# A change to a kernel

A Trainium2 kernel in raw Bass. Each change is traced through the code before it is run; then its result is given, and at the end why.

## The inputs

From the reference program:

~~~python
D_MODEL = 1024
BATCH = 1
SEQ = 512
DEPTH = 1
POOL_WINDOWS = (2, 4, 8, 16)
N_POOL_GROUPS = len(POOL_WINDOWS)
POOL_WIDTH = D_MODEL
POOL_GROUP = POOL_WIDTH // N_POOL_GROUPS
HEAD_DIM = 64
N_Q_HEADS = D_MODEL // HEAD_DIM
N_KV_HEADS = 2
GQA_GROUP = N_Q_HEADS // N_KV_HEADS
WINDOW = 128
BLOCK = 128
ROPE_DIM = HEAD_DIM // 4
ROPE_THETA = 500000.0
Q_WIDTH = N_Q_HEADS * HEAD_DIM
KV_WIDTH = N_KV_HEADS * HEAD_DIM
D_FF = 2816
CONV_WIDTH = 3
EPS = 1e-6
IN_WIDTH = POOL_WIDTH + Q_WIDTH + 2 * KV_WIDTH + 2 * D_MODEL
N_META = 16
GRID_W = 64
DN_HEADS = 4
DN_HEAD_DIM = 128
DN_WIDTH = DN_HEADS * DN_HEAD_DIM
DN_CHUNK = 64
CONV_W = 5
AT_Q_HEADS = 8
AT_KV_HEADS = 2
AT_HEAD_DIM = 64
AT_WIDTH = AT_Q_HEADS * AT_HEAD_DIM
AT_KV_WIDTH = AT_KV_HEADS * AT_HEAD_DIM
Q_BLOCK = 128
ROPE_THETA_2 = 10000.0
ROPE_AXIS_DIM = AT_HEAD_DIM // 2
D_FF_2 = 4 * D_MODEL
MIX_WIDTH = DN_WIDTH + AT_WIDTH
IN_COLS = 4 * DN_WIDTH + 4 * DN_HEADS + AT_WIDTH + 2 * AT_KV_WIDTH
def setup_inputs(seed=0):
    out = dict(first_inputs(seed))
    for name, value in second_inputs(seed + 1).items():
        if name != "x":
            out[name + "_2"] = value
    return out
def setup_inputs(seed=0):
    import zlib
    import numpy as np
    out = dict(_drawn_inputs(seed))
    spreads = {}
    factors = {'q_norm': 8.0,
     'k_norm': 8.0,
     'sinks': 53.69,
     'conv_b': 3.098,
     'dn_out_norm_2': 11.736,
     'q_norm_2': 24.29,
     'k_norm_2': 24.654,
     'norm_mix_pre_2': 2.869,
     'norm_mix_post_2': 4.116,
     'norm_mlp_pre_2': 15.132,
     'norm_mlp_post_2': 57.929}
    for name, (base, spread) in spreads.items():
        noise = np.random.default_rng([zlib.crc32(name.encode()), seed]).standard_normal(out[name].shape)
        drawn = base * np.exp(spread * noise) if base else spread * noise
        out[name] = __import__('jax').numpy.asarray(drawn.astype(out[name].dtype))
    for name, factor in factors.items():
        out[name] = (out[name] * factor).astype(out[name].dtype)
    return out
~~~

## The kernel

This version passes the check below. Parts that the changes do not touch are left out, as marked.

~~~python
from contextlib import ExitStack
import concourse.bass as bass
import numpy as np
from concourse import mybir
P = 128
F32 = mybir.dt.float32
F32R = mybir.dt.float32r
I32 = mybir.dt.int32
ALU = mybir.AluOpType
ACT = mybir.ActivationFunctionType
AX = mybir.AxisListType.X
T = 512
META = 16
L = META + T
HALF = L // 2
D = 1024
KT = D // P
EPS = 1e-6
FF = 2816
FT = FF // P
FF2 = 4 * D
FT2 = FF2 // P
# ... lines 23 to 35 left out
U_DOWN2 = U_UP2 + FT2
# ... lines 37 to 86 left out
def wait(eng, sem, value):
    if isinstance(value, int) and value <= 0:
        return
    eng.wait_ge(sem, value)
# ... lines 91 to 98 left out
def build(nc, w_stream, w_ba, x_t, vec, cst, cst1, cst2, pos, out):
    ctx = ExitStack()
    with ctx:
# ... lines 102 to 105 left out
        ps = ctx.enter_context(nc.psum_tensor("ps", [P, 8, 512], F32))
        raw = [sb(f"raw{i}", [P, 8, P]) for i in range(2)]
        w_hi = [sb(f"w_hi{i}", [P, 8, P], F32R) for i in range(4)]
        w_lo = [sb(f"w_lo{i}", [P, 8, P], F32R) for i in range(4)]
        xT = sb("xT", [P, KT, L])
# ... lines 111 to 118 left out
        g_hi = sb("g_hi", [P, 4, T], F32R)
        g_lo = sb("g_lo", [P, 4, T], F32R)
# ... lines 121 to 123 left out
        AC = 23700
        with nc.sbuf_tensor("arena_r", [P, AC], F32R) as arena_r:
            pass
        arena = sb("arena", [P, AC])
        def cst_ap(name, w=P, at=0):
            return C[:, COFF[name] + at:COFF[name] + at + w]
        def vcol(name, i=0):
            return V[:, VOFF[name] + i:VOFF[name] + i + 1]
# ... lines 132 to 161 left out
        ar.at = mid + 8 * T
# ... lines 163 to 169 left out
        n_sq = nrm(2, L)
        n_h = nrm(2, L)
        n_rs = arena[:, AC - 5 * L:AC - 4 * L]
        n_ri = arena[:, AC - 6 * L:AC - 5 * L]
# ... lines 174 to 194 left out
        ar.at = p4
# ... lines 196 to 223 left out
        F2 = arena[:, 0:8 * T].rearrange("p (a b) -> p a b", b=T)
# ... lines 225 to 231 left out
        split_done = [sem(f"split_done{i}") for i in range(4)]
# ... lines 233 to 251 left out
        S = {n: sem(n) for n in names}
# ... lines 253 to 255 left out
        def rounds(u, i=0):
            return u // 4 + i + 1
# ... lines 258 to 261 left out
        def product(eng, u, i=0):
            eng.wait_ge(unit_done[u % 4], rounds(u, i))
        def rep(eng, n, body, first=1):
            for i in range(min(first, n)):
                body(i)
            if n > first:
                with eng.Fori(first, n, 1) as i:
                    body(i)
        def ds(i, n=1):
            return slice(i, i + n) if isinstance(i, int) else bass.ds(i, n)
# ... lines 272 to 275 left out
        def q32(b):
            return slice(32 * b, 32 * b + 32)
        def half(d, second):
            return slice(64, 128) if bool(d) != bool(second) else slice(0, 64)
# ... lines 280 to 288 left out
        def lev_act(name, g, n=0):
            return LEV_ACT[name] + g * (4 if name in ("Y5", "X5") else 1) + n
        def lev_dve(name, g=0, n=0):
            return LEV_DVE[name] + g * (2 if name == "Y5" else 1) + n
        Xc, Yc = [BE, AL], [AL, BE]
        ROT1 = [(m + 8 if m < 8 else m - 8) if m < 16 else m for m in range(32)]
        ROT2 = [(m + 16) % 32 for m in range(32)]
        REAL = slice(META, L)
        halves = [slice(0, HALF), slice(HALF, L)]
        block = ctx.enter_context(nc.Block())
        @block.sync
        def _(sp):
            sp.dma_start(xT[:, 0:4, :], x_t[:, 0:4, :]).then_inc(S["x_loaded0"], 16)
            def load(i):
                for j in range(4):
                    if j >= 2:
                        sp.wait_ge(split_done[j - 2], i + 1)
                    elif not isinstance(i, int) or i > 0:
                        sp.wait_ge(split_done[j + 2], i)
                    sp.dma_start(raw[j % 2][:].rearrange("p a b -> p (a b)"),
                                 w_stream[ds(4 * i + j), :, :].rearrange("a p n -> p (a n)")
                                 ).then_inc(raw_ready[j % 2], 16)
                    if isinstance(i, int) and i == 0:
                        if j == 0:
                            sp.dma_start(xT[:, 4:8, :], x_t[:, 4:8, :]).then_inc(S["x_loaded1"], 16)
                        if j == 1:
                            sp.dma_start(C[:], cst).then_inc(S["c_loaded"], 16)
                if isinstance(i, int) and i == 0:
                    sp.dma_start(band[:], cst1).then_inc(S["misc_loaded"], 16)
                    sp.dma_start(posi, pos).then_inc(S["misc_loaded"], 16)
            N_FIRST = U_UP // 4 + 2
            rep(sp, N_FIRST, load)
            sp.wait_ge(S["x_ready"], 1)
            sp.dma_start(arena[:, p4 + 2 * L + 640:p4 + 4 * L + 640], cst2).then_inc(S["c2_loaded"], 16)
            sp.dma_start(wba32, w_ba).then_inc(S["ba_loaded"], 16)
            with sp.Fori(N_FIRST, N_UNITS // 4, 1) as i:
                load(i)
            for f in range(KT):
                if f >= 4:
                    sp.wait_ge(S["x_ready"], 24 + f - 3)
                else:
                    sp.wait_ge(S["x_pool"], f + 1)
                sp.dma_start(out[:, f, :], xT[:, f, REAL]).then_inc(S["out_done"], 16)
            sp.wait_ge(S["out_done"], 16 * KT)
        @block.gpsimd
        def _(pool):
            def split(i, held=None):
                for j in range(4):
                    if held == j:
                        pool.wait_ge(S["h_ready"], parts_before(3) if j == 3 else parts_before(4))
                    pool.wait_ge(raw_ready[j % 2], 16 * (2 * i + j // 2 + 1))
                    if not isinstance(i, int) or i > 0:
# ... lines 341 to 343 left out
                    else:
                        pool.nop(nofuse=True)
                        pool.wait_ge(S["ones_ready"], 1)
                        if isinstance(i, int) and i == 0 and j == 1:
                            pool.wait_ge(S["h_ready"], KT)
                        pool.tensor_scalar(w_hi[j][:], raw[j % 2][:], 1.0, 1.0, ALU.mult, ALU.mult).then_inc(S["pool_step"], 1)
                        if isinstance(i, int) and i == 0:
                            pool.wait_ge(S["pool_step"], j + 1)
                        else:
                            pool.wait_ge(S["pool_step"], 4 * i + (j + 1 - 4 * (HIGH_ROUNDS - 1)))
                    pool.tensor_tensor(w_lo[j][:], raw[j % 2][:], w_hi[j][:], ALU.subtract).then_inc(split_done[j], 1)
            n0, n = U_DN2 // 4 + 2, U_OUT2 // 4 + 1
            rep(pool, U_UP // 4, split, HIGH_ROUNDS)
            split(U_UP // 4, 3)
            with pool.Fori(U_UP // 4 + 1, U_DN2 // 4 - 1, 1) as i:
                split(i)
            split(U_DN2 // 4 - 1, 0)
            with pool.Fori(U_DN2 // 4, n0, 1) as i:
                split(i)
# ... lines 363 to 405 left out
            for st in range(NB):
                for d in range(2):
                    blk = blk_at(st, d)
                    wait(pool, s_done[d], 2 * st)
                    pool.tensor_tensor(KDt[:, d, :, :], ktok[:, blk, :, :],
                                       KDB[:, blk, 4 * d:4 * d + 4].unsqueeze(2).to_broadcast([P, 4, P]), ALU.mult
                                       ).then_inc(kdt_ready[d], 1)
                if st < 3:
                    queries(st + 1)
            n = U_OUT2 // 4 + 1
            with pool.Fori(n, N_UNITS // 4, 1) as i:
                split(i)
            for f in range(4):
                pool.wait_ge(S["f2_ready"], f + 2)
                pool.tensor_tensor(xT[:, f, REAL], xT[:, f, REAL], arena[:, f * T:(f + 1) * T], ALU.add).then_inc(S["x_pool"], 1)
        @block.scalar
        def _(act):
            step = Steps(act, S["act_step"])
            def a(o, i, f, **kw):
                return nc.scalar.activation(o, i, f, **kw)
            def square(n, f, src, cols):
                wait(act, S["sq_used"], 8 * n + f - 1)
                a(n_sq[:, f % 2, 0:cols], src, ACT.Square).then_inc(S["sq_ready"], 1)
# ... lines 429 to 434 left out
            def root(n, src, w):
                if n == 0:
                    act.wait_ge(S["sum_done"], 1)
                else:
                    act.wait_ge(S["sq_used"], 8 * (n + 1))
                inverse_root(src, w(n_rs), w(n_ri), 1.0 / D, vcol("eps"), S["rs_ready"])
            def first(x):
# ... lines 442 to 449 left out
            for p in range(2):
                act.wait_ge(S[f"x_loaded{p}"], 16)
                act.wait_ge(S["v_loaded"], 16)
                for f in range(4 * p, 4 * p + 4):
                    a(h_hi5[:, f, :], xT[:, f, REAL], ACT.Copy, scale=vcol("attn_norm", f)).then_inc(S["hi_ready"], 1)
                for f in range(4 * p, 4 * p + 4):
                    a(SQ[:, f, :], xT[:, f, REAL], ACT.Square).then_inc(S["sq_ready"], 1)
            def weight_high(u):
                act.wait_ge(raw_ready[u % 2], 16 * (u // 2 + 1))
                act.wait_ge(unit_done[u % 4], u // 4)
                a(w_hi[u % 4][:], raw[u % 2][:], ACT.Copy).then_inc(S["w_high"], 1)
# ... lines 461 to 467 left out
            a(rope_c, ab, ACT.Sin, scale=-1.0, bias=vcol("half_pi")).then_inc(S["rope_ready"], 1)
# ... lines 469 to 471 left out
            def qk_in(t, n, u, gain):
                act.wait_ge(S["in_scaled"], t + 1 if t == 0 else t + 2)
                wait(act, S["qk_side"], t - 1)
                wait(act, S["qk_dve"], t - 1)
# ... lines 476 to 501 left out
            def pooled_out(k):
                product(act, U_PM + k)
                for j in range(4):
                    a(U[:, 4 * k + j, REAL], ps[:, 4 + j, :], ACT.Copy, scale=vcol("pool_scale", 4 * k + j)).then_inc(S["pm_read"], 1)
            def gate(i):
# ... lines 507 to 512 left out
                if i < 8:
                    a(GA[:, i, :], ps[:, i % 2, :], ACT.Tanh, scale=0.5, bias=vcol("b_gate", 8 + i)).then_inc(S["tile_read"], 1)
                else:
                    wait(act, S["gp_done"], i - 9)
                    a(tg[:, i % 2, :], ps[:, i % 2, :], ACT.Tanh, scale=0.5, bias=vcol("b_gate", i - 8)).then_inc(S["tile_read"], 1)
# ... lines 518 to 702 left out
            for n in range(NB):
                for d in range(2):
                    act.wait_ge(S["d_done"], 2 * n + d + 1)
                    wait(act, S["qd_ready"], 2 * n + d - 3)
# ... lines 707 to 754 left out
            for st in range(NB):
                for d in range(2):
                    for j in range(2):
                        act.wait_ge(vn_done[d], 2 * st + j + 1)
                        if j == 0:
                            wait(act, o_done[d], st)
                        a(VN[:, d, 2 * j:2 * j + 2, :], heads(4 * d + j)[:, 0:2, :], ACT.Copy).then_inc(vn_ready[d], 1)
                wait(act, S["z_done"], st)
# ... lines 763 to 771 left out
            for h in range(4):
                a(head_sq[h], OD[:, h, :], ACT.Square).then_inc(S["on_sq"], 1)
# ... lines 774 to 782 left out
            mixb = F2
            for f in range(KT):
# ... lines 785 to 787 left out
                if f == KT - 1:
                    square(3, f, ps[:, f % 2, :], T)
                a(mixb[:, f, :], ps[:, f % 2, :], ACT.Copy)
                if f < KT - 1:
                    square(3, f, ps[:, f % 2, :], T)
            root(3, ps[:, 7, :], first)
            for f in range(KT):
                act.wait_ge(S["x_ready"], 16 + f + 1)
                a(h_hi5[:, f, :], xT[:, f, REAL], ACT.Copy, scale=vcol("mlp_pre", f)).then_inc(S["hi_ready"], 1)
            for f in range(KT):
                square(4, f, xT[:, f, REAL], T)
            root(4, ps[:, 7, :], first)
            def up2(i):
                for q in range(4):
                    act.wait_ge(S["relu_ready"], 4 * i + q + 1)
                    a(M2[:, ds(4 * i + q), :].rearrange("p a b -> p (a b)"), rb[:, q, :], ACT.Square).then_inc(S["m2_ready"], 1)
            rep(act, FT2 // 4 - 1, up2)
            us = U_DOWN2
            m_high(M2, "m2_ready", FT2)(0)
            up2(FT2 // 4 - 1)
            with act.Fori(1, FT2 // 4, 1) as i:
                m_high(M2, "m2_ready", FT2)(i)
            for f in range(KT):
                act.wait_ge(S["f_done"], 8 + f + 1)
                square(5, f, ps[:, f, :], T)
            root(5, ps[:, 0, :], first)
        @block.tensor
        def _(pe):
            mm = nc.tensor.matmul
            def unit(u, i, work):
                pe.wait_ge(split_done[u % 4], rounds(u, i))
                last = work(w_hi[u % 4], w_lo[u % 4])
                last.then_inc(unit_done[u % 4], 1)
            def tile(u, i, dst, pieces=None):
                a_hi, a_lo = (h_hi, h_lo) if pieces else (h_hi5, h_lo5)
                def work(hi, lo):
                    for k in range(KT):
                        for n, (w, h) in enumerate(((hi, a_hi), (hi, a_lo), (lo, a_hi))):
                            for p, cols in enumerate(pieces or (slice(0, T),)):
# ... lines 827 to 830 left out
            def tile_pair(u, n, dst, pieces=None, order=range(KT), ready=None):
                a_hi, a_lo = (h_hi, h_lo) if pieces else (h_hi5, h_lo5)
                for e in range(2):
                    pe.wait_ge(split_done[(u + e) % 4], rounds(u + e))
                for c, k in enumerate(order):
# ... lines 836 to 839 left out
                    for e in range(2):
                        hi, lo = w_hi[(u + e) % 4], w_lo[(u + e) % 4]
                        for m, (w, h) in enumerate(((hi, a_hi), (hi, a_lo), (lo, a_hi))):
                            for p, cols in enumerate(pieces or (slice(0, T),)):
# ... lines 844 to 847 left out
            def tile_group(u, n, count):
                for e in range(count):
                    pe.wait_ge(split_done[(u + e) % 4], rounds(u + e))
                for k in range(KT):
                    pe.wait_ge(S["h_ready"], parts_before(n) + k + 1)
                    for e in range(count):
                        hi, lo = w_hi[(u + e) % 4], w_lo[(u + e) % 4]
# ... lines 855 to 858 left out
            def sum_first():
                pe.wait_ge(S["sq_used"], 8)
                mm(ps[:, 7, :], ones[:], n_rs[:, 0:T], start=True, stop=True).then_inc(S["sum_done"], 1)
            def sum_all(n, dst, cols):
                pe.wait_ge(S["sq_used"], 8 * n + 7)
                for p, c in enumerate(cols):
                    mm(dst[p], ones[:], n_rs[:, c], start=True, stop=False)
                pe.wait_ge(S["sq_ready"], 8 * n + 8)
                for p, c in enumerate(cols):
                    last = mm(dst[p], ones[:], n_sq[:, 1, c], start=False, stop=True)
                last.then_inc(S["sq_used"], 1)
            ALL = [slice(0, T)]
            pe.wait_ge(S["ones_ready"], 1)
            def first_tile(u, dst):
                hi, lo = w_hi[u % 4], w_lo[u % 4]
# ... lines 874 to 878 left out
                pe.wait_ge(split_done[u % 4], 1)
# ... lines 880 to 884 left out
            for f in range(2, 8):
                if f == 3:
                    sum_first()
                wait(pe, S["tile_read"], f - 3)
                tile(U_POOLIN + f, 0, [ps[:, f % 4, :]])
            def qk_side(t):
                pe.wait_ge(S["tile_read"], (9 if t == 0 else t + 10))
                wait(pe, S["qk_sqrt"], t - 1)
# ... lines 893 to 898 left out
            for t in range(1, 9):
                pe.wait_ge(S["tile_read"], t + 8)
                tile(U_Q + t - 1, 0, [ps[:, (9 + t) % 2, :]])
                if t == 3:
                    pe.wait_ge(S["qk_dve"], 1)
                    mm(ps[:, 6, :], cst_ap("swap"), KA, start=True, stop=True).then_inc(S["kb_done"], 1)
                    pe.wait_ge(S["rs_ready"], 1)
# ... lines 906 to 926 left out
            def scores(n):
                blk, g, half = n // 4, n // 2 % 2, n % 2
                wait(pe, S["s_read"], n)
# ... lines 930 to 938 left out
            def turn(n):
                blk = n // 4
                pe.wait_ge(S["p_ready"], n + 1)
                wait(pe, S["pT_copied"], n)
# ... lines 943 to 947 left out
            def values(n):
                blk, g, half = n // 4, n // 2 % 2, n % 2
                pe.wait_ge(S["pT_copied"], n + 1)
                wait(pe, S["o_read"], n // 2 - 1)
# ... lines 952 to 980 left out
            for f in range(1, KT):
                if f > 1:
                    pe.wait_ge(S["x_ready"], f - 1)
                    tile(U_OUT + f, 0, [ps[:, f % 2, :]])
            def up(i):
                for q in range(4):
# ... lines 987 to 991 left out
                    if isinstance(i, int):
                        wait(pe, S["up_read"], 4 * i + q - 3)
# ... lines 994 to 996 left out
            pe.wait_ge(S["x_ready"], 8)
            rep(pe, FT // 2, up)
            last_read = (S["up_read"], 2 * FT)
            def down(us, n0, i, j, start, stop):
                pe.wait_ge(S["ms_ready"], n0 + 4 * i + j + 1)
                def work(hi, lo):
                    for f in (4, 5, 6, 7, 0, 1, 2, 3):
                        if start and f == 0:
                            pe.wait_ge(*last_read)
                        for n, (w, h) in enumerate(((hi, g_hi), (hi, g_lo), (lo, g_hi))):
                            last = mm(ps[:, f, :], w[:, f, :], h[:, j, :], start=(start and n == 0), stop=(stop and n == 2),
                                      skip_group_check=True)
                    return last
                unit(us + j, i, work)
            def down4(us, n0, first, final):
                def body(i):
                    for j in range(4):
                        down(us, n0, i, j, first and isinstance(i, int) and i == 0 and j == 0, final and j == 3)
                return body
            def down_last(u0, j0, n):
                for e in range(2):
                    pe.wait_ge(split_done[(u0 + e) % 4], rounds(u0 + e))
                pe.wait_ge(S["ms_ready"], n)
                for f in range(KT):
                    for e in range(2):
                        hi, lo = w_hi[(u0 + e) % 4], w_lo[(u0 + e) % 4]
                        for m, (w, h) in enumerate(((hi, g_hi), (hi, g_lo), (lo, g_hi))):
                            last = mm(ps[:, f, :], w[:, f, :], h[:, j0 + e, :], start=False, stop=(e == 1 and m == 2),
                                      skip_group_check=True)
                        if f == KT - 1 and e == 0:
                            last.then_inc(unit_done[u0 % 4], 1)
                    last.then_inc(S["f_done"], 1)
                pe.wait_ge(S["f_done"], 8 * (1 if u0 < U_AT2 else 2))
                pe.nop(nofuse=True).then_inc(unit_done[(u0 + 1) % 4], 1)
            rep(pe, 5, down4(U_DOWN, 0, True, False))
            down_last(U_DOWN + FT - 2, 0, FT)
            pe.wait_ge(S["x_ready"], 10)
            sum_all(2, [ps[:, 0, 0:HALF], ps[:, 1, 0:HALF]], halves)
            pe.wait_ge(S["rs_ready"], 3)
            def two(t):
                return [ps[:, 2 * (t % 2), 0:HALF], ps[:, 2 * (t % 2) + 1, 0:HALF]]
            def wide(n, u):
                wait(pe, S["t2_read"], n - 1)
                if n == 3:
                    pe.wait_ge(S["bat_ready"], 2)
                tile(u, 0, [ps[:, 2 * (n % 2), :]], [REAL])
            def k2_side(t):
                pe.wait_ge(S["t2_read"], 1 if t == 0 else t + 2)
                wait(pe, S["k2_sqrt"], t)
# ... lines 1046 to 1049 left out
                for c, part in enumerate(halves if t == 0 else ALL):
                    dst, src = (ps[:, 4 + c, 0:HALF], sq2[0][:, part]) if t == 0 else (ps[:, 4, :], sq2[t % 2][:, REAL])
# ... lines 1052 to 1055 left out
            for k in range(KT):
                for n, h in enumerate((h_hi, h_lo)):
# ... lines 1058 to 1079 left out
            def scores2(q):
                blk, m = q // 4, q % 4
                wait(pe, S["e2_ready"], 2 * q)
# ... lines 1083 to 1088 left out
            def turn2(n):
                pe.wait_ge(S["p2_ready"], n + 1)
                wait(pe, S["pT2_copied"], n)
                wait(pe, S["o2_read"], n // 2)
# ... lines 1093 to 1115 left out
            def wide_part(d, ks):
                u = U_DN2 + d
                if ks.start == 0:
# ... lines 1119 to 1121 left out
                    pe.wait_ge(split_done[u % 4], rounds(u))
# ... lines 1123 to 1300 left out
            def output(st, d):
                wait(pe, od_ready[d], st)
# ... lines 1303 to 1325 left out
            for f in range(1, KT):
                if f > 1:
                    wait(pe, S["sq_ready"], 24 + f - 1)
                    tile(U_OUT2 + f, 0, [ps[:, f % 2, :]])
            sum_all(3, [ps[:, 7, :]], ALL)
            pe.wait_ge(S["rs_ready"], 4)
            def up2(i):
                if isinstance(i, int):
                    tile_group(U_UP2, 5, 4)
                    sum_all(4, [ps[:, 7, :]], ALL)
                    return
                for q in range(4):
                    pe.wait_ge(S["relu_ready"], 4 * i + (q - 3))
                    tile(U_UP2 + q, i, [ps[:, q, :]])
            rep(pe, FT2 // 4, up2)
            last_read = (S["m2_ready"], FT2)
            rep(pe, FT2 // 4 - 1, down4(U_DOWN2, FT, True, False))
            for j in range(2):
                down(U_DOWN2, FT, FT2 // 4 - 1, j, False, False)
            down_last(U_DOWN2 + FT2 - 2, 2, FT + FT2)
            pe.wait_ge(S["f2_ready"], 1)
            sum_all(5, [ps[:, 0, :]], ALL)
        @block.vector
        def _(dve):
            v = nc.vector
            step = Steps(dve, S["dve_step"])
            def parts(n, cols, normal, count=KT):
                w = cols.stop - cols.start
                hi, lo = (h_hi, h_lo) if cols.start == 0 else (h_hi5, h_lo5)
                def low(f):
                    dve.wait_ge(S["hi_ready"], parts_before(n) + f + 1)
                    v.tensor_tensor(lo[:, f, :], n_h[:, f % 2, 0:w], hi[:, f, :], ALU.subtract).then_inc(S["h_ready"], 1)
                for f in range(count):
# ... lines 1359 to 1361 left out
                    if f:
                        low(f - 1)
                low(count - 1)
            def gained(name, cols):
                w = cols.stop - cols.start
                def normal(f, dst):
                    v.scalar_tensor_tensor(out=dst, in0=xT[:, f, cols], scalar=vcol(name, f), in1=n_ri[:, 0:w],
# ... lines 1369 to 1372 left out
            def low_of(name, n, f):
                dve.wait_ge(S["hi_ready"], parts_before(n) + f + 1)
                v.scalar_tensor_tensor(out=h_lo5[:, f, :], in0=xT[:, f, REAL], scalar=vcol(name, f), in1=h_hi5[:, f, :],
                                       op0=ALU.mult, op1=ALU.subtract).then_inc(S["h_ready"], 1)
            for f in range(KT):
                low_of("attn_norm", 0, f)
            for f in range(1, KT):
                dve.wait_ge(S["sq_ready"], f + 1)
                if f > 1:
                    dve.wait_ge(S["sq_used"], f)
                v.tensor_tensor(n_rs[:, 0:T], n_rs[:, 0:T] if f > 1 else SQ[:, 0, :], SQ[:, f, :], ALU.add
                                ).then_inc(S["sq_used"], 2 if f == 1 else 1)
# ... lines 1385 to 1388 left out
            dve.wait_ge(S["rs_ready"], 1)
            def pool_in(f):
                product(dve, U_POOLIN + f)
                v.tensor_tensor(U[:, f, REAL], ps[:, f % 4, :], n_ri[:, 0:T], ALU.mult).then_inc(S["tile_read"], 1)
            def scaled_in(u, bank):
                product(dve, u)
                v.tensor_tensor(ps[:, bank, :], ps[:, bank, :], n_ri[:, 0:T], ALU.mult).then_inc(S["in_scaled"], 1)
# ... lines 1396 to 1417 left out
            def windows(g):
                u2 = U[:, 2 * g:2 * g + 2, :]
                dve.wait_ge(S["tile_read"], 2 * g + 2)
                wait(dve, S["win_ready"], g)
                src, d = u2, 1
                for n in range(g + 1):
                    dst = (W0, W1)[n % 2]
                    lo = 2 * d - 1
# ... lines 1426 to 1433 left out
                v.scalar_tensor_tensor(out=u2[:, :, META + 16:L], in0=src[:, :, META + 16:L], scalar=1.0 / d,
                                       in1=u2[:, :, META + 16:L], op0=ALU.mult, op1=ALU.subtract).then_inc(S["win_ready"], 1)
            def last_window(n):
                u2 = U[:, 6:8, :]
                dve.wait_ge(S["win_ready"], 3)
                if n < 4:
                    d = 2 ** n
                    lo = 2 * d - 1
# ... lines 1442 to 1449 left out
                if n == 5:
                    step.settle()
                    v.scalar_tensor_tensor(out=u2[:, :, META + 16:L], in0=W0[:, :, META + 16:L], scalar=1.0 / 16,
                                           in1=u2[:, :, META + 16:L], op0=ALU.mult, op1=ALU.subtract).then_inc(S["win_ready"], 1)
# ... lines 1454 to 1502 left out
            def masked_max(n):
                b = 16 * (n % 2)
                lo = 0 if n >= 4 else P
                s = sm[n % 2][:, :, lo:256]
                dve.wait_ge(S["s_ready"], n + 1)
                wait(dve, S["pT_ready"], n - 1)
# ... lines 1509 to 1522 left out
                v.tensor_tensor(four(4), four(0), hs, ALU.add).then_inc(S["mx_ready"], 1)
            def normalise(n):
                b = 16 * (n % 2)
                lo = 0 if n >= 4 else P
# ... lines 1527 to 1533 left out
                v.tensor_tensor(s, s, den.unsqueeze(2).to_broadcast([P, 4, 256 - lo]), ALU.mult).then_inc(S["p_ready"], 1)
            def gate_pool(i):
                dve.wait_ge(S["tile_read"], 26 + i + 1)
                dve.wait_ge(S["pm_read"], 8)
                v.scalar_tensor_tensor(out=U[:, i, REAL], in0=tg[:, i % 2, :], scalar=1.0, in1=U[:, i, REAL],
                                       op0=ALU.add, op1=ALU.mult).then_inc(S["gp_done"], 1)
            def attn_out(n):
# ... lines 1541 to 1544 left out
                v.scalar_tensor_tensor(out=ga, in0=ga, scalar=1.0, in1=ps[:, 6 + n // 2 % 2, :].rearrange("p (a b) -> p a b", b=P),
                                       op0=ALU.add, op1=ALU.mult).then_inc(S["o_read"], 1)
# ... lines 1547 to 1566 left out
            def mixed(f, dst):
# ... lines 1568 to 1570 left out
                    dve.wait_ge(S["tile_read"], 34)
                if f == 3:
                    attn_out(15)
                if f == 4:
                    dve.wait_ge(S["o_read"], 8)
                v.scalar_tensor_tensor(out=dst, in0=GA[:, f, :], scalar=0.5, in1=U[:, f, REAL], op0=ALU.mult, op1=ALU.add
                                       ).then_inc(S["hn_ready"], 1)
            parts(1, REAL, mixed)
            def add_squares(n, f, w=T):
                if f == 0 or f == KT - 1:
                    return
                dve.wait_ge(S["sq_ready"], 8 * n + f + 1)
                if f > 1:
                    dve.wait_ge(S["sq_used"], 8 * n + f)
                v.tensor_tensor(n_rs[:, 0:w], n_rs[:, 0:w] if f > 1 else n_sq[:, 0, 0:w], n_sq[:, f % 2, 0:w], ALU.add
                                ).then_inc(S["sq_used"], 2 if f == 1 else 1)
            for f in range(KT):
                product(dve, U_OUT + f)
                v.tensor_tensor(xT[:, f, REAL], xT[:, f, REAL], ps[:, f % 2, :], ALU.add).then_inc(S["x_ready"], 1)
                if 0 < f < 7:
                    add_squares(1, f - 1)
            for f in range(KT):
                low_of("ffn_norm", 2, f)
                if f == 4:
                    add_squares(1, 6)
            dve.wait_ge(S["rs_ready"], 2)
            def up(i):
                for h in range(2):
                    j = 2 * i + h
                    for e, dst in ((0, cg), (1, cv)):
                        q = 2 * h + e
                        w = VOFF["conv_w"] + e * FT
                        if h == 0 and e == 0:
                            product(dve, U_UP, i)
                            v.tensor_tensor(ps[:, 0, :], ps[:, 0, :], n_ri[:, 0:T], ALU.mult).then_inc(S["up_scaled"], 1)
                        if q < 3:
                            product(dve, U_UP + q + 1, i)
                            v.tensor_tensor(ps[:, q + 1, :], ps[:, q + 1, :], n_ri[:, 0:T], ALU.mult).then_inc(S["up_scaled"], 1)
                        dve.wait_ge(S["up_act"], 4 * i + q + 1)
                        v.scalar_tensor_tensor(out=dst[:, h, 1:T], in0=ps[:, q, 0:T - 1], scalar=V[:, ds(j + (w + 2 * FT))],
                                               in1=dst[:, h, 1:T], op0=ALU.mult, op1=ALU.add).then_inc(S["dve_up"], 1)
                        dve.wait_ge(S["dve_up"], 4 * i + q + 1)
                        v.scalar_tensor_tensor(out=dst[:, h, 2:T], in0=ps[:, q, 0:T - 2], scalar=V[:, ds(j + w)],
                                               in1=dst[:, h, 2:T], op0=ALU.mult, op1=ALU.add).then_inc(S["up_read"], 1)
# ... lines 1615 to 1619 left out
            def m_low(src, n0, j, i):
                dve.wait_ge(S["ms_hi"], n0 + 4 * i + j + 1)
                v.tensor_tensor(g_lo[:, j, :], src[:, ds(4 * i + j), :].rearrange("p a b -> p (a b)"), g_hi[:, j, :],
                                ALU.subtract).then_inc(S["ms_ready"], 1)
# ... lines 1624 to 1639 left out
            v.tensor_tensor(two_rows, cst_ap("ident", 16)[0:48], cst_ap("ident", 16, 32)[0:48], ALU.add).then_inc(S["ba_split"], 1)
            dve.wait_ge(S["ba_split"], 3)
            v.tensor_tensor(wba[:, :, 32:48], wba32, wba[:, :, 0:16], ALU.subtract).then_inc(S["ba_split"], 1)
            for f in range(KT):
                dve.wait_ge(S["f_done"], f + 1)
                v.tensor_tensor(xT[:, f, REAL], xT[:, f, REAL], ps[:, f, :], ALU.add).then_inc(S["x_ready"], 1)
                if f:
                    add_squares(2, f - 1, L)
            dve.wait_ge(S["rs_ready"], 3)
# ... lines 1649 to 1660 left out
            def one_plus():
                dve.wait_ge(S["tab_ready"], 1)
                v.tensor_scalar(tb[3], tb[2], 1.0, None, ALU.add).then_inc(S["ba_ready"], 1)
# ... lines 1664 to 1683 left out
            def sums_read():
# ... lines 1685 to 1687 left out
                v.tensor_tensor(KD, ps[:, 6, 40:80].rearrange("p (a b) -> p a b", b=8), GCC, ALU.subtract).then_inc(S["ba_ready"], 1)
# ... lines 1689 to 1789 left out
            for n in range(NB):
                for d in range(2):
                    sp = 3 - blk_at(n, d)
# ... lines 1793 to 1908 left out
            for f in range(4):
                dve.wait_ge(S["att_hi"], f + 1)
                v.tensor_tensor(h_lo5[:, 4 + f, :], AQ[:, f, :], h_hi5[:, 4 + f, :], ALU.subtract).then_inc(S["att_ready"], 1)
# ... lines 1912 to 1924 left out
            def add_normed(src, name, f):
# ... lines 1926 to 1928 left out
                v.tensor_tensor(xT[:, f, REAL], xT[:, f, REAL], src[:, f, :], ALU.add).then_inc(S["x_ready"], 1)
            for f in range(KT):
                add_squares(3, f)
            dve.wait_ge(S["rs_ready"], 4)
            def low(f):
                dve.wait_ge(S["hi_ready"], parts_before(5) + f + 1)
                v.scalar_tensor_tensor(out=h_lo5[:, f, :], in0=xT[:, f, REAL], scalar=vcol("mlp_pre", f), in1=h_hi5[:, f, :],
                                       op0=ALU.mult, op1=ALU.subtract).then_inc(S["h_ready"], 1)
            for f in range(KT):
                add_normed(mixb, "mix_post", f)
                if f:
                    low(f - 1)
            low(KT - 1)
            for f in range(KT):
                add_squares(4, f)
            dve.wait_ge(S["rs_ready"], 5)
            def up2(i):
                for q in range(4):
                    product(dve, U_UP2 + q, i)
                    if isinstance(i, int):
                        wait(dve, S["m2_ready"], 4 * i + q - 3)
                    else:
                        dve.wait_ge(S["m2_ready"], 4 * i + (q - 3))
                    v.scalar_tensor_tensor(out=rb[:, q, :], in0=ps[:, q, :], scalar=0.0, in1=n_ri[:, 0:T], op0=ALU.max, op1=ALU.mult
                                           ).then_inc(S["relu_ready"], 1)
            rep(dve, FT2 // 4 - 1, up2)
            low4(M2, FT)(0)
            up2(FT2 // 4 - 1)
            with dve.Fori(1, FT2 // 4, 1) as i:
                low4(M2, FT)(i)
            dve.wait_ge(S["sq_ready"], 40 + 1)
            v.tensor_copy(F2[:, 0, :], ps[:, 0, :]).then_inc(S["f2_ready"], 1)
            for f in range(KT):
                add_squares(5, f)
            dve.wait_ge(S["f2_ready"], 1)
            dve.wait_ge(S["rs_ready"], 6)
            def scaled(f):
                v.scalar_tensor_tensor(out=F2[:, f, :], in0=ps[:, f, :] if f else F2[:, f, :], scalar=vcol("mlp_post", f),
                                       in1=n_ri[:, 0:T], op0=ALU.mult, op1=ALU.mult).then_inc(S["f2_ready"], 1)
            def added(f):
                dve.wait_ge(S["f2_ready"], f + 2)
                v.tensor_tensor(xT[:, f, REAL], xT[:, f, REAL], F2[:, f, :], ALU.add).then_inc(S["x_ready"], 1)
            for f in range(KT):
                scaled(f)
            for f in range(4, KT):
                added(f)
def _tiles(w):
    k, n = w.shape
    return w.reshape(k // P, P, n // P, P).transpose(2, 1, 0, 3).reshape(n // P, P, k)
def _cols(v):
    return np.ascontiguousarray(np.asarray(v).reshape(-1, P).T)
def kernel(**inputs):
    import concourse.bacc as _bacc
    from concourse.bass_utils import run_bass_kernel_spmd as _run
    I = {k: np.asarray(v) for k, v in inputs.items()}
    w_in, w_up, w_in2 = I["w_in"][0], I["w_up"][0], I["w_in_2"][0]
    t_in = _tiles(w_in)
    t_up = np.stack([_tiles(w_up[:, :FF]), _tiles(w_up[:, FF:])], 1).reshape(2 * FT, P, D)
    pool = I["w_pool"][0].reshape(2, 2, 2, P, 2, P).transpose(0, 3, 1, 4, 2, 5).reshape(2, P, D)
    t_at = _tiles(w_in2[:, 2064:2832])
    stream = np.concatenate([
        t_in[0:8], t_in[16:18], t_in[8:16], pool, t_in[26:34], t_in[18:26], _tiles(I["w_out"][0]), t_up,
        I["w_down"][0].reshape(FT, P, D), t_at[4:6], t_at[0:4], _tiles(w_in2[:, 0:2048]), _tiles(I["w_out_2"][0]),
        _tiles(I["w_up_2"][0]), I["w_down_2"][0].reshape(FT2, P, D)])
# ... lines 1993 to 2016 left out
~~~

## The check

Each version is built for the chip and then run in the instruction-level simulator with its race detector on. The run must end, and the outputs must be finite and agree with the reference within bounds. A version can fail by a data race, a semaphore race, a deadlock, NaN or inf, wrong values, a read of memory that it has not written, or a refusal by the build. The simulator fills memory that was never written with NaN and refuses most reads of bytes that still belong to an earlier tile.

## Change 1, to the kernel above

~~~diff
--- before.py
+++ after.py
@@ -295,6 +295,8 @@
         ROT2 = [(m + 16) % 32 for m in range(32)]
         REAL = slice(META, L)
         halves = [slice(0, HALF), slice(HALF, L)]
+        sides = [slice(0, T // 2), slice(T // 2, T)]
+        TAIL_POOL = 5
         block = ctx.enter_context(nc.Block())
         @block.sync
         def _(sp):
@@ -323,13 +325,14 @@
             sp.dma_start(wba32, w_ba).then_inc(S["ba_loaded"], 16)
             with sp.Fori(N_FIRST, N_UNITS // 4, 1) as i:
                 load(i)
-            for f in range(KT):
-                if f >= 4:
-                    sp.wait_ge(S["x_ready"], 24 + f - 3)
-                else:
-                    sp.wait_ge(S["x_pool"], f + 1)
-                sp.dma_start(out[:, f, :], xT[:, f, REAL]).then_inc(S["out_done"], 16)
-            sp.wait_ge(S["out_done"], 16 * KT)
+            for c, side in enumerate(sides):
+                for f in range(KT):
+                    if c and f >= TAIL_POOL:
+                        sp.wait_ge(S["x_ready"], 24 + f - TAIL_POOL + 1)
+                    else:
+                        sp.wait_ge(S["x_pool"], 8 * c + f + 1)
+                    sp.dma_start(out[:, f, side], xT[:, f, META + side.start:META + side.stop]).then_inc(S["out_done"], 16)
+            sp.wait_ge(S["out_done"], 2 * 16 * KT)
         @block.gpsimd
         def _(pool):
             def split(i, held=None):
@@ -415,9 +418,11 @@
             n = U_OUT2 // 4 + 1
             with pool.Fori(n, N_UNITS // 4, 1) as i:
                 split(i)
-            for f in range(4):
-                pool.wait_ge(S["f2_ready"], f + 2)
-                pool.tensor_tensor(xT[:, f, REAL], xT[:, f, REAL], arena[:, f * T:(f + 1) * T], ALU.add).then_inc(S["x_pool"], 1)
+            for c, side in enumerate(sides):
+                for f in range(TAIL_POOL if c else KT):
+                    pool.wait_ge(S["f2_ready"], 2 + 8 * c + f + 1)
+                    x = xT[:, f, META + side.start:META + side.stop]
+                    pool.tensor_tensor(x, x, F2[:, f, side], ALU.add).then_inc(S["x_pool"], 1)
         @block.scalar
         def _(act):
             step = Steps(act, S["act_step"])
@@ -807,10 +812,14 @@
             up2(FT2 // 4 - 1)
             with act.Fori(1, FT2 // 4, 1) as i:
                 m_high(M2, "m2_ready", FT2)(i)
-            for f in range(KT):
-                act.wait_ge(S["f_done"], 8 + f + 1)
-                square(5, f, ps[:, f, :], T)
-            root(5, ps[:, 0, :], first)
+            for c, side in enumerate(sides):
+                for f in range(KT):
+                    act.wait_ge(S["f_done"], 8 + 8 * c + f + 1)
+                    wait(act, S["sq_used"], 8 * (5 + c) + f - 1)
+                    a(n_sq[:, f % 2, side], ps[:, f, side], ACT.Square).then_inc(S["sq_ready"], 1)
+                    if c and f == 0:
+                        root(5, ps[:, 0, sides[0]], lambda x: x[:, sides[0]])
+            root(6, ps[:, 0, sides[1]], lambda x: x[:, sides[1]])
         @block.tensor
         def _(pe):
             mm = nc.tensor.matmul
@@ -1028,6 +1037,21 @@
                     last.then_inc(S["f_done"], 1)
                 pe.wait_ge(S["f_done"], 8 * (1 if u0 < U_AT2 else 2))
                 pe.nop(nofuse=True).then_inc(unit_done[(u0 + 1) % 4], 1)
+            def down_sides(u0, j0, n):
+                for e in range(2):
+                    pe.wait_ge(split_done[(u0 + e) % 4], rounds(u0 + e))
+                pe.wait_ge(S["ms_ready"], n)
+                for c, side in enumerate(sides):
+                    for f in range(KT):
+                        for e in range(2):
+                            hi, lo = w_hi[(u0 + e) % 4], w_lo[(u0 + e) % 4]
+                            for m, (w, h) in enumerate(((hi, g_hi), (hi, g_lo), (lo, g_hi))):
+                                last = mm(ps[:, f, side], w[:, f, :], h[:, j0 + e, side], start=False, stop=(e == 1 and m == 2),
+                                          skip_group_check=True)
+                        last.then_inc(S["f_done"], 1)
+                        if c and f == 0:
+                            pe.wait_ge(S["f2_ready"], 1)
+                            sum_all(5, [ps[:, 0, sides[0]]], sides[0:1])
             rep(pe, 5, down4(U_DOWN, 0, True, False))
             down_last(U_DOWN + FT - 2, 0, FT)
             pe.wait_ge(S["x_ready"], 10)
@@ -1342,9 +1366,9 @@
             rep(pe, FT2 // 4 - 1, down4(U_DOWN2, FT, True, False))
             for j in range(2):
                 down(U_DOWN2, FT, FT2 // 4 - 1, j, False, False)
-            down_last(U_DOWN2 + FT2 - 2, 2, FT + FT2)
-            pe.wait_ge(S["f2_ready"], 1)
-            sum_all(5, [ps[:, 0, :]], ALL)
+            down_sides(U_DOWN2 + FT2 - 2, 2, FT + FT2)
+            pe.wait_ge(S["f2_ready"], 2)
+            sum_all(6, [ps[:, 0, sides[1]]], sides[1:2])
         @block.vector
         def _(dve):
             v = nc.vector
@@ -1576,13 +1600,14 @@
                 v.scalar_tensor_tensor(out=dst, in0=GA[:, f, :], scalar=0.5, in1=U[:, f, REAL], op0=ALU.mult, op1=ALU.add
                                        ).then_inc(S["hn_ready"], 1)
             parts(1, REAL, mixed)
-            def add_squares(n, f, w=T):
+            def add_squares(n, f, w=T, at=0):
                 if f == 0 or f == KT - 1:
                     return
                 dve.wait_ge(S["sq_ready"], 8 * n + f + 1)
                 if f > 1:
                     dve.wait_ge(S["sq_used"], 8 * n + f)
-                v.tensor_tensor(n_rs[:, 0:w], n_rs[:, 0:w] if f > 1 else n_sq[:, 0, 0:w], n_sq[:, f % 2, 0:w], ALU.add
+                c = slice(at, at + w)
+                v.tensor_tensor(n_rs[:, c], n_rs[:, c] if f > 1 else n_sq[:, 0, c], n_sq[:, f % 2, c], ALU.add
                                 ).then_inc(S["sq_used"], 2 if f == 1 else 1)
             for f in range(KT):
                 product(dve, U_OUT + f)
@@ -1956,22 +1981,32 @@
             up2(FT2 // 4 - 1)
             with dve.Fori(1, FT2 // 4, 1) as i:
                 low4(M2, FT)(i)
-            dve.wait_ge(S["sq_ready"], 40 + 1)
-            v.tensor_copy(F2[:, 0, :], ps[:, 0, :]).then_inc(S["f2_ready"], 1)
+            def first_bank(c):
+                dve.wait_ge(S["f_done"], 8 + 8 * c + 1)
+                v.tensor_copy(F2[:, 0, sides[c]], ps[:, 0, sides[c]]).then_inc(S["f2_ready"], 1)
+            def scaled(c, f):
+                side = sides[c]
+                v.scalar_tensor_tensor(out=F2[:, f, side], in0=ps[:, f, side] if f else F2[:, f, side], scalar=vcol("mlp_post", f),
+                                       in1=n_ri[:, side], op0=ALU.mult, op1=ALU.mult).then_inc(S["f2_ready"], 1)
+            first_bank(0)
             for f in range(KT):
-                add_squares(5, f)
-            dve.wait_ge(S["f2_ready"], 1)
+                add_squares(5, f, T // 2)
+            first_bank(1)
+            for f in range(3):
+                add_squares(6, f, T // 2, T // 2)
+            dve.wait_ge(S["f2_ready"], 2)
             dve.wait_ge(S["rs_ready"], 6)
-            def scaled(f):
-                v.scalar_tensor_tensor(out=F2[:, f, :], in0=ps[:, f, :] if f else F2[:, f, :], scalar=vcol("mlp_post", f),
-                                       in1=n_ri[:, 0:T], op0=ALU.mult, op1=ALU.mult).then_inc(S["f2_ready"], 1)
-            def added(f):
-                dve.wait_ge(S["f2_ready"], f + 2)
-                v.tensor_tensor(xT[:, f, REAL], xT[:, f, REAL], F2[:, f, :], ALU.add).then_inc(S["x_ready"], 1)
             for f in range(KT):
-                scaled(f)
-            for f in range(4, KT):
-                added(f)
+                scaled(0, f)
+                if f < 4:
+                    add_squares(6, f + 3, T // 2, T // 2)
+            dve.wait_ge(S["rs_ready"], 7)
+            for f in range(KT):
+                scaled(1, f)
+            for f in range(TAIL_POOL, KT):
+                dve.wait_ge(S["f2_ready"], 10 + f + 1)
+                x = xT[:, f, META + sides[1].start:L]
+                v.tensor_tensor(x, x, F2[:, f, sides[1]], ALU.add).then_inc(S["x_ready"], 1)
 def _tiles(w):
     k, n = w.shape
     return w.reshape(k // P, P, n // P, P).transpose(2, 1, 0, 3).reshape(n // P, P, k)
~~~

### Trace

1. Hunks in order.
 - Setup: `sides` = columns 0:256 and 256:512; `TAIL_POOL = 5`.
 - Sync: 16 output DMAs by side and f, waiting on `x_pool` or `x_ready`; final `out_done` is 256.
 - Pool: 8 adds for side 0 and 5 for side 1, on `F2`, `xT`, `f2_ready`, `x_pool`.
 - Scalar: squares per side from `ps[:, f, side]`, then `root(5)` and `root(6)`.
 - Tensor: `down_sides` replaces the second `down_last`, with `sum_all(5)` inside and `sum_all(6)` after, both in bank 0.
 - Vector: `add_squares` gains `at`; `first_bank`, `scaled(c, f)` and three side-1 adds replace the old tail. The wait `sq_ready, 41` before the bank 0 copy is gone.

2. `f_done` counts. The first down leaves 8. `down_sides` makes 9..16 for side 0 and 17..24 for side 1. Scalar waits `8 + 8 * c + f + 1`: 9, 12 at f=3, 16, then 17..24. `first_bank` waits for 9 and 17. They agree.

3. Does the missing `unit_done` increment strand a wait? The two units are the last of the stream (`w_down_2` ends it), and `rounds` or `u // 4` waits ask only for earlier rounds. No printed consumer follows. Line 341-343 is left out, but it belongs to a split of a round that exists, and there is no further round.

4. `sq_used` and `sq_ready`. Entering the tail both are 40. Side 0: DVE f=1 gives 42, f=2..6 give 43..47. Scalar at f=3 waits 42, at f=7 waits 46. `sum_all(5)` waits `sq_used` 47 and `sq_ready` 48, then gives 48. Side 1 f=0 waits 47 and gives `sq_ready` 49. `root(5)` waits 48. Side 1 f=1 waits 48 and gives `sq_ready` 50. DVE `add_squares(6, 1)` waits 50 and gives `sq_used` 50; f=6 gives 55. `sum_all(6)` waits 55 and 56, gives 56, and `root(6)` waits for that. The mixed increments are chained: the DVE's move from 48 follows the scalar square that waited for PE's 48. No cycle.

5. `f2_ready`: the two copies give 1 and 2; `scaled(0, f)` gives 3..10; `scaled(1, f)` gives 11..18. Pool waits 3..10 and 11..15. DVE adds at f=5..7 wait 16..18. `x_pool` reaches 8 and then 13; sync asks at most 13. `x_ready` goes 25, 26, 27, and sync asks `24 + f - 5 + 1` = 25, 26, 27. These close.

6. SBUF bytes. `n_rs[:, c]`, `n_sq[:, f % 2, c]` and `n_ri[:, side]` are disjoint between sides, so `root(5)` on 0:256 cannot touch the DVE sums at 256:512. `F2[:, f, side]` is written before Pool reads it by the counts of step 5. Pool touches only SBUF. Output ranges are 16:272 and 272:528, within L = 528.

7. Accumulation bits. `sum_all(5)` has `start=True` in bank 0, which by the Trainium skill's PSUM page clears the written bits of the whole 2 KiB bank but no data. Would that break side 1 of bank 0? Its last accumulating matmul comes just before, at `if c and f == 0`, and PE matmuls complete in order. The data stays for the readers. `sum_all(6)` clears again after side 0's sum was read by `root(5)`. Values stay right.

8. Who may be in a bank together? The skill's PSUM page says that any two different engines in one bank and quadrant at once collide, disjoint columns and two reads included. Each bank here is 512 fp32, so both sides of a given f share one bank.

9. Bank 0, first copy. Scalar waits `f_done` 9 and reads `ps[:, 0, side]` for Square. DVE in `first_bank(0)` waits the same `f_done` 9 and reads `ps[:, 0, sides[0]]`. Neither waits for the other. The old code waited for `sq_ready` 41 before its copy, which put it behind the square; that edge is removed. Both engines are released by one increment and read all partitions, so an overlap is the expected schedule.

10. Bank 0, second trip. After `last.then_inc(S["f_done"], 1)` gives 17, PE waits only `f2_ready` 1 and `sq_used` 47, then writes `ps[:, 0, sides[0]]`, and waits `sq_ready` 48 before its second matmul there. Scalar, released by 17 with `sq_used` 47, reads `ps[:, 0, sides[1]]`, and DVE's `first_bank(1)` reads it too. Nothing holds the PE sum until `sq_ready` 49 or `f2_ready` 2. This is a PE write against scalar and vector reads of one bank.

11. Also before that: PE's side 1 matmuls of bank 0 start with no wait after `f_done` 16, while the side 0 square and copy of bank 0 are ordered against them only by elapsed time. Banks 1..7 of side 1 come after `sum_all(5)`, whose `sq_ready` 48 covers all side 0 squares.

12. `scaled(0, f)` reads banks 1..7 on DVE while PE and scalar handle side 1. For f=1, `add_squares(6, 3)` has not run yet, but `sq_ready` 51 covers banks 0..2. For f=5..7 the last wait seen is `sq_ready` 55, covering banks 0..6. Bank 7 is therefore unordered with PE's `f_done` 24 matmuls and with the scalar square of bank 7.

13. Weighing. Counts, bytes and values all close, so deadlock and wrong sums are unlikely. Bank ordering does not close: the copy in step 9 is met first, then the write against reads in step 10. By exact bytes these accesses are disjoint or read-only, so a detector that looked only at bytes would let the version through. Since the check counts PSUM bank conflicts among races, the forecast is a data race in bank 0.

Verdict before the run: it fails with a data race (chance of passing: 36 in 100).

### Result

The version failed with a data race.

~~~text
PsumBankConflict: PSUM bank conflict (core 0): Activation READ(ps) and the earlier DVE READ(ps) both use PSUM bank 0, partitions 0-31, and nothing orders them: the earlier instruction is DVE instruction #1090 and engine Activation is only synchronized with DVE instructions through #1089.
Prior Instruction I-9340 : DVE TensorCopy wait:S[f_done]>=9 out=[dt.float32@arena_set:[[23700, 128], [1, 256]]] in=[dt.float32@ps_set:[[4096, 128], [1, 256]]]  update:S[f2_ready]++1
Current Instruction I-2128 : ACT Activation wait:S[sq_used]>=39 out=[dt.float32@arena_set+21588:[[23700, 128], [1, 256]]] in=[dt.float32@ps_set:[[4096, 128], [1, 256]], 0, 1, 0] func=ActivationFunctionType.Square  update:S[sq_ready]++1
~~~

## Trying a fix

Step 9 found it: Activation's Square and DVE #1090, the `TensorCopy` on `f_done` 9, both read bank 0; Activation knows DVE through #1089. A repair can restore `sq_ready` 41 (49 for side 1) before each copy, and must order the pairs of steps 10, 11 and 12.

~~~diff
--- before.py
+++ after.py
@@ -1044,4 +1044,6 @@
                 for c, side in enumerate(sides):
                     for f in range(KT):
+                        if c and f == 0:
+                            pe.wait_ge(S["f2_ready"], 1)
                         for e in range(2):
                             hi, lo = w_hi[(u0 + e) % 4], w_lo[(u0 + e) % 4]
@@ -1051,5 +1053,5 @@
                         last.then_inc(S["f_done"], 1)
                         if c and f == 0:
-                            pe.wait_ge(S["f2_ready"], 1)
+                            pe.wait_ge(S["f2_ready"], 2)
                             sum_all(5, [ps[:, 0, sides[0]]], sides[0:1])
             rep(pe, 5, down4(U_DOWN, 0, True, False))
@@ -1983,5 +1985,5 @@
                 low4(M2, FT)(i)
             def first_bank(c):
-                dve.wait_ge(S["f_done"], 8 + 8 * c + 1)
+                dve.wait_ge(S["sq_ready"], 40 + 8 * c + 1)
                 v.tensor_copy(F2[:, 0, sides[c]], ps[:, 0, sides[c]]).then_inc(S["f2_ready"], 1)
             def scaled(c, f):
@@ -1998,4 +2000,6 @@
             dve.wait_ge(S["rs_ready"], 6)
             for f in range(KT):
+                if f == KT - 1:
+                    dve.wait_ge(S["sq_ready"], 56)
                 scaled(0, f)
                 if f < 4:
~~~

Bank 0 now runs square, copy, side 1 matmuls, square, copy, `sum_all(5)`, `root(5)`; bank 7 is read by `scaled(0, 7)` only after its square. The new waits close no cycle: `sq_ready` 49 needs `f_done` 17 and `sq_used` 47, and `sq_ready` 56 needs `sq_used` 54, all given earlier. No count changes. What remains is a risk in left-out lines such as `inverse_root`, or in values not yet compared, which is small. Chance of passing: 88 in 100.

The patched version passed the check.

The run confirms that the four edits together leave no conflict that the check finds, no deadlock and no wrong value; no edit was tested alone, and the patched version was not run on a chip. The patch cures the fault and keeps the side split. It gives up some overlap: the side 1 matmuls of banks 1..7 now also wait for the second square and copy of bank 0. The later `pe.wait_ge(S["f2_ready"], 2)` is now redundant.

## Why change 1 failed

The deciding rule comes from both the message and the Trainium skill's PSUM page: two engines may not be in one bank and quadrant unordered, reads included. Before the change, `dve.wait_ge(S["sq_ready"], 40 + 1)` kept the copy behind the square.

A run on a chip could go wrong: the PSUM page measured ScalarE reads against VectorE reads of one bank raising `PSUM_COLLISION`, mostly with wrong data. This kernel on a chip: not run.

The trace in hindsight. Step 9 decided it.

Step 12 is false in "For f=1, `add_squares(6, 3)` has not run yet": it runs right after `scaled(0, 0)` and waits `sq_ready` 52, so `scaled(0, 1)` follows 52, not 51. The bank 7 finding stands, since the last such wait is 55.

The result settles that the check counts two reads; its message speaks of bank and partitions, but these two reads cover the same columns, so disjoint columns were not put to the test. The conflicts of steps 10, 11 and 12 follow from the code but were not reported; the patched version orders each of them. Unlisted by the trace is `root(5)` reading bank 0 beside `first_bank(1)`, likewise unordered in the failing version; the wait for `f2_ready` 2 before `sum_all(5)` orders that pair too. Step 3 leaned partly on left-out lines.

To carry over. When a PSUM tile's work is split by columns or a reader's wait is moved to the producer's semaphore, list every engine that touches that bank and require that any two accesses by different engines to the same bank and quadrant are ordered, directly or through a chain of waits, reads included.
